# A change to a kernel

A Trainium2 kernel in Tile. Each change is traced through the code before it is run; then its result is given, and at the end why.

## The inputs

From the reference program:

~~~python
D_MODEL = 1024
BATCH = 1
SEQ = 512
DEPTH = 2
N_META = 16
N_MIXERS = 2
SB_HEADS = 16
SB_HEAD_DIM = D_MODEL // SB_HEADS
Q_BLOCK = 128
LRU_WIDTH = D_MODEL
LRU_BLOCKS = 8
LRU_BLOCK_DIM = LRU_WIDTH // LRU_BLOCKS
CONV_WIDTH = 4
LRU_C = 8.0
D_FF = 4 * D_MODEL
EPS = 1e-6
N_SB_LAYERS = (DEPTH + 1) // 2
N_LRU_LAYERS = DEPTH // 2
kernel_name = "hybrid_stickbreak_rglru_meta"
_drawn_inputs = setup_inputs
def setup_inputs(seed: int = 0) -> dict:
    key = jax.random.key(seed)
    ks = jax.random.split(key, 20)
    f32 = jnp.float32
    D = D_MODEL
    def nrm(k, shape, scale):
        return jax.random.normal(k, shape, f32) * scale
    a0 = jax.random.uniform(ks[11], (N_LRU_LAYERS, LRU_WIDTH), f32, 0.9, 0.999)
    return {
        "x": nrm(ks[0], (BATCH, SEQ, D), 1.0),
        "meta_tokens": nrm(ks[1], (N_META, D), 1.0),
        "norm_mix": 1.0 + nrm(ks[2], (DEPTH, D), 0.02),
        "norm_mlp": 1.0 + nrm(ks[3], (DEPTH, D), 0.02),
        "sb_w_qkv": nrm(ks[4], (N_SB_LAYERS, D, 3 * D), D ** -0.5),
        "sb_w_o": nrm(ks[5], (N_SB_LAYERS, D, D), D ** -0.5),
        "lru_w_in": nrm(ks[6], (N_LRU_LAYERS, D, 2 * LRU_WIDTH), D ** -0.5),
        "lru_conv_w": nrm(ks[7], (N_LRU_LAYERS, CONV_WIDTH, LRU_WIDTH), CONV_WIDTH ** -0.5),
        "lru_conv_b": nrm(ks[8], (N_LRU_LAYERS, LRU_WIDTH), 0.01),
        "lru_w_rg": nrm(ks[9], (N_LRU_LAYERS, LRU_BLOCKS, LRU_BLOCK_DIM, LRU_BLOCK_DIM), LRU_BLOCK_DIM ** -0.5),
        "lru_b_rg": nrm(ks[10], (N_LRU_LAYERS, LRU_WIDTH), 0.01),
        "lru_w_ig": nrm(ks[12], (N_LRU_LAYERS, LRU_BLOCKS, LRU_BLOCK_DIM, LRU_BLOCK_DIM), LRU_BLOCK_DIM ** -0.5),
        "lru_b_ig": nrm(ks[13], (N_LRU_LAYERS, LRU_WIDTH), 0.01),
        "lru_lambda": jnp.log(a0) - jnp.log1p(-a0),
        "lru_w_out": nrm(ks[14], (N_LRU_LAYERS, LRU_WIDTH, D), LRU_WIDTH ** -0.5),
        "mlp_w_up": nrm(ks[15], (DEPTH, D, D_FF), D ** -0.5),
        "mlp_w_down": nrm(ks[16], (DEPTH, D_FF, D), D_FF ** -0.5),
        "norm_final": 1.0 + nrm(ks[17], (D,), 0.02),
    }
def setup_inputs(seed=0):
    import zlib
    import numpy as np
    out = dict(_drawn_inputs(seed))
    spreads = {}
    factors = {'norm_mix': 3.06,
     'lru_conv_b': 26.629,
     'lru_b_rg': 149.399,
     'lru_b_ig': 78.94,
     'norm_final': 23.411,
     'norm_mlp': 4.435}
    for name, (base, spread) in spreads.items():
        noise = np.random.default_rng([zlib.crc32(name.encode()), seed]).standard_normal(out[name].shape)
        drawn = base * np.exp(spread * noise) if base else spread * noise
        out[name] = __import__('jax').numpy.asarray(drawn.astype(out[name].dtype))
    for name, factor in factors.items():
        out[name] = (out[name] * factor).astype(out[name].dtype)
    return out
~~~

## The kernel

This version passes the check below. Parts that the changes do not touch are left out, as marked.

~~~python
from contextlib import ExitStack
import concourse.bass as bass
import concourse.tile as tile
from concourse import mybir
from concourse._compat import with_exitstack
F32 = mybir.dt.float32
F32R = mybir.dt.float32r
AF = mybir.ActivationFunctionType
ALU = mybir.AluOpType
PSUM = bass.MemoryType.PSUM
P = 128
KC = 8
NM = 16
S = 512
T = NM + S
HT = T // 2
# ... lines 17 to 20 left out
ALL = ((0, HT), (HT, HT))
REAL = ((NM, S),)
(V_MIX0, V_MLP0, V_MIX1, V_MLP1, V_FIN) = range(0, 40, 8)
# ... lines 24 to 26 left out
HP = 400
W3, W2, W1, W0 = 304, 272, 400, 512
@with_exitstack
def tile_hybrid_trunk(ctx: ExitStack, tc: tile.TileContext, h0, vec, wqk, wv, wo, wob,
# ... lines 31 to 33 left out
    const = ctx.enter_context(tc.tile_pool(name="const", bufs=1))
    xsp = ctx.enter_context(tc.tile_pool(name="xsp", bufs=1))
    hsp = ctx.enter_context(tc.tile_pool(name="hsp", bufs=2))
    wp = ctx.enter_context(tc.tile_pool(name="wp", bufs=2))
    stp = ctx.enter_context(tc.tile_pool(name="stp", bufs=1))
    def f32(ap):
        return ap.bitcast(F32)
    def split(src, hi, lo, hi_eng=None, lo_eng=None):
        if hi_eng is None or hi_eng is act:
            act.activation(out=hi, in_=src, func=AF.Copy)
        else:
            hi_eng.tensor_copy(out=hi, in_=src)
        (lo_eng or dve).tensor_tensor(out=lo, in0=src, in1=f32(hi), op=ALU.subtract)
    runs = {"set": None, "before": [], "now": []}
    def after(ins, earlier):
        for i in earlier:
            tc.add_manual_dep(ins.ins, i.ins.name,
                              mybir.DependencyInfo(mybir.DependencyClass.NoSync, mybir.DependencyReason.DATA),
                              reason="table set order")
    def table(out, in_, func, tset, **kw):
        if runs["set"] != tset:
            runs["before"], runs["now"], runs["set"] = runs["now"], [], tset
            if tset == "natural_log_exp_and_others":
                pre = act.preload_act_table_set(tset)
                after(pre, runs["before"])
                runs["before"] = [pre]
        ins = act.activation(out=out, in_=in_, func=func, **kw)
        after(ins, runs["before"])
        runs["now"].append(ins)
        return ins
# ... lines 64 to 69 stand in the diff
        lo = wp.tile([P, KC * P], F32R, tag="wlo", name="wlo")
        split(raw[:, :n], hi[:, :n], lo[:, :n], hi_eng, lo_eng)
        return hi, lo
    def mm(o, lhsT, rhs, start, stop):
# ... lines 74 to 89 stand in the diff
    xl = [xsp.tile([P, T], F32R, name=f"xl{c}") for c in range(KC)]
    xs = {"h": xh, "l": xl}
    def xs_write(c, h_c, g0, c0=0):
        xh, xl = xs["h"], xs["l"]
        g = vecs[:, g0 + c:g0 + c + 1]
        act.activation(out=xh[c][:, c0:T], in_=h_c[:, c0:T], func=AF.Copy, scale=g)
        dve.scalar_tensor_tensor(out=xl[c][:, c0:T], in0=h_c[:, c0:T], scalar=g, in1=f32(xh[c][:, c0:T]),
                                 op0=ALU.mult, op1=ALU.subtract)
    ones = const.tile([P, P], F32, name="ones")
    dve.memset(ones, -1.0)
    eps = const.tile([P, 1], F32, name="eps")
    dve.memset(eps, EPS)
    class Norm:
        def __init__(self, c0=0):
            self.c0, self.first = c0, True
            self.acc = stp.tile([P, T], F32, tag="acc", name="acc")
        def add(self, c, h_c):
            c0 = self.c0
            if self.first:
                self.first = False
                act.activation(out=self.acc[:, c0:T], in_=h_c[:, c0:T], func=AF.Square)
            else:
                sq = stp.tile([P, T], F32, tag="sq", name="sq")
                act.activation(out=sq[:, c0:T], in_=h_c[:, c0:T], func=AF.Square)
                dve.tensor_tensor(out=self.acc[:, c0:T], in0=self.acc[:, c0:T], in1=sq[:, c0:T], op=ALU.add)
        def finish(self, ps, cols):
            rstd = stp.tile([P, T], F32, tag="rstd", name="rstd")
            for i, (c0, w) in enumerate(cols):
                pe.matmul(out=ps[i], lhsT=ones, rhs=self.acc[:, c0:c0 + w], start=True, stop=True)
                table(out=rstd[:, c0:c0 + w], in_=ps[i], func=AF.Sqrt, tset=SQRT, scale=-1.0 / (KC * P), bias=eps)
                dve.reciprocal(out=rstd[:, c0:c0 + w], in_=rstd[:, c0:c0 + w])
            return rstd
    cc = const.tile([P, 8], F32, name="cc")
    xs_mlp0 = []
    hs = [None, None]
    def h_chunk(c):
        return hs[c // 4][:, c % 4, :]
    def attention_layer():
        ap_ = ctx_a.enter_context(tc.tile_pool(name="attn", bufs=1))
        gps = ctx_a.enter_context(tc.tile_pool(name="gps", bufs=2, space=PSUM))
        zps = ctx_a.enter_context(tc.tile_pool(name="zps", bufs=4, space=PSUM))
        ops = ctx_a.enter_context(tc.tile_pool(name="ops", bufs=1, space=PSUM))
        def gtile():
            return gps.tile([P, S], F32, tag="g", name="g")
        def ztile():
            return zps.tile([P, S], F32, tag="z", name="z")
# ... lines 136 to 149 stand in the diff
            nrm.add(c, h_chunk(c))
        ident = ap_.tile([P, P], F32R, name="ident")
        ntri = ap_.tile([P, P], F32R, name="ntri")
        nones = ap_.tile([P, P], F32R, name="nones")
        m3 = ap_.tile([P, W3], F32R, name="m3")
        m2 = ap_.tile([P, W2], F32R, name="m2")
        m0 = ap_.tile([P, 256], F32R, name="m0")
        def aff(t, base, mult, step, op, fill):
            pool.affine_select(out=t, in_=t, pattern=[[step, t.shape[1]]], base=base,
                               channel_multiplier=mult, compare_op=op, fill=fill)
        scr = tmp("sp", 7)
        t_ = scr[:, 0:P]
        pool.memset(t_, 1.0)
        aff(t_, 0, 1, -1, ALU.is_equal, 0.0)
# ... lines 164 to 166 left out
        pool.tensor_copy(out=nones, in_=t_)
# ... lines 168 to 171 left out
        aff(t_, NM, -1, 1, ALU.is_gt, NEG)
        pool.tensor_copy(out=m0, in_=t_)
        scr = tmp("sp", 7)
        t_ = scr[:, 0:W2]
        pool.memset(t_, 0.0)
        aff(t_, 0, -1, 1, ALU.is_gt, NEG)
        pool.tensor_copy(out=m2, in_=t_)
        scr = tmp("sp", 7)
        pool.memset(scr[:, 0:W3], 0.0)
        aff(scr[:, 0:256], -112, -1, 1, ALU.is_gt, NEG)
        aff(scr[:, 256:272], 0, -1, 1, ALU.is_gt, NEG)
        aff(scr[:, 272:288], 112, -1, 1, ALU.is_gt, NEG)
        aff(scr[:, 272:288], -112, 1, 0, ALU.is_ge, NEG)
        pool.tensor_copy(out=m3, in_=scr[:, 0:W3])
        win0 = (0, 128, 256, 384, T - P)
        rstd8 = ap_.tile([P, T], F32, name="rstd8")
        rtok = ap_.tile([P, 5], F32, name="rtok")
# ... lines 189 to 205 stand in the diff
                gemm([g[:, 0:n]], [(c0, n)],
                     [(hi[:, k * P:(k + 1) * P], lo[:, k * P:(k + 1) * P], xh[k], xl[k]) for k in range(KC)])
                gs.append(g)
            return gs
        def qk_out(gs, scale):
            t = ap_.tile([P, T], F32, tag="qk32", name="qk32", bufs=2)
            for g, (c0, n) in zip(gs, ALL):
                with tc.high_priority(HP):
                    dve.tensor_tensor(out=t[:, c0:c0 + n], in0=g[:, 0:n], in1=scale[:, c0:c0 + n], op=ALU.mult)
            return t
        lo_h, hi_h = slice(0, 64), slice(64, 128)
        sides = ((lo_h, hi_h), (hi_h, lo_h))
        def put_q(t):
            q = vqp.tile([P, 2, 2, T], F32R, tag="q", name="q")
            for e, (own, oth) in enumerate(sides):
                act.activation(out=q[own, e, 0, :], in_=t[own, :], func=AF.Copy)
                dve.tensor_tensor(out=q[own, e, 1, :], in0=t[own, :], in1=f32(q[own, e, 0, :]), op=ALU.subtract)
                nc.sync.dma_start(out=f32(q[oth, e, :, :]), in_=f32(q[own, e, :, :]))
            return q
        def put_k(t):
            kk = ap_.tile([P, 2, T], F32R, tag="k", name="k", bufs=2)
            for e, (own, oth) in enumerate(sides):
                act.activation(out=kk[own, e, :], in_=t[own, :], func=AF.Copy)
                dve.tensor_tensor(out=kk[oth, e, :], in0=t[own, :], in1=f32(kk[own, e, :]), op=ALU.subtract)
            return kk
        def make_qk(p):
            t = qk_out(qk_mm(p, gtile), rstd8)
            with tc.high_priority(HP):
                q = put_q(t)
# ... lines 235 to 248 stand in the diff
            for k in range(KC):
                mm(pv, xh[k][:, t0:t0 + P], vhi[:, k, :], k == 0, False)
                mm(pv, xl[k][:, t0:t0 + P], vhi[:, k, :], False, False)
                mm(pv, xh[k][:, t0:t0 + P], vlo[:, k, :], False, k == KC - 1)
        def v_out(v2, pv, w):
            pv4 = pv.rearrange("p (a b d) -> p a b d", a=2, b=2)
            r = rtok[:, w:w + 1]
            for e in range(2):
                act.activation(out=v2[:, w, :, 3 * e, :], in_=pv4[:, :, e, :], func=AF.Copy, scale=r)
                dve.scalar_tensor_tensor(out=v2[:, w, :, 1 + e, :], in0=pv4[:, :, e, :], scalar=r,
                                         in1=f32(v2[:, w, :, 3 * e, :]), op0=ALU.mult, op1=ALU.subtract)
        def v2tile():
            return vqp.tile([P, 5, 2, 4, 64], F32R, tag="v2", name="v2")
        def make_v(g):
            with tc.high_priority(HP):
                vw = v_load(g)
            v2 = v2tile()
            for w in range(5):
                gt = gtile()
                v_mm(gt[:, 0:256], w, *vw)
                with tc.high_priority(HP):
                    v_out(v2, gt[:, 0:256], w)
            return v2
        def heads(p, q, kk, v2):
            po = [ops.tile([P, S], F32, tag=f"o{e}", name=f"o{e}") for e in range(2)]
            width = {3: 288, 2: W2, 1: W1, 0: S}
            z, sp, sh, sl = {}, {}, {}, {}
            def vst(w, e):
                return v2[:, w, p % 2, 2 * e:2 * e + 2, :]
            def z_mm(zt, e, t0, c, tok, w, start):
                ks = kk[:, e, t0:t0 + P]
                mm(zt[:, c:c + w], ks, q[:, e, 0, tok:tok + w], start, False)
                mm(zt[:, c:c + w], ks, q[:, e, 1, tok:tok + w], False, False)
            def do_z(t, e):
                zt = z[t, e] = ztile()
                if t == 3:
                    mm(zt[:, 0:W3], ident, m3, True, False)
                    z_mm(zt, e, 384, 0, 272, 256, False)
                    z_mm(zt, e, 0, 256, 0, 16, False)
                    z_mm(zt, e, T - P, 272, 512, 16, False)
                elif t == 2:
                    mm(zt[:, 0:W2], ident, m2, True, False)
                    z_mm(zt, e, 256, 0, 256, W2, False)
                elif t == 1:
                    z_mm(zt, e, 128, 0, 128, W1, True)
                    mm(zt[:, 0:256], ident, m2[:, 0:256], False, False)
                else:
                    z_mm(zt, e, 0, 0, NM, S, True)
                    mm(zt[:, 0:256], ident, m0, False, False)
            def two(src, w, htag, ltag, bufs, hi_eng, lo_eng):
                h_, l_ = tmp(htag, bufs, F32R), tmp(ltag, bufs, F32R)
                split(src[:, 0:w], h_[:, 0:w], l_[:, 0:w], hi_eng, lo_eng)
                return h_, l_
            def do_soft(t, e):
                w, zt = width[t], z[t, e]
                a = sp[t, e] = tmp("sp", 7)
                act.activation(out=a[:, 0:w], in_=zt[:, 0:w], func=AF.Abs)
                table(out=a[:, 0:w], in_=a[:, 0:w], func=AF.Exp, tset=LNEXP, scale=-1.0)
                table(out=a[:, 0:w], in_=a[:, 0:w], func=AF.Ln, tset=LNEXP, bias=1.0)
                dve.scalar_tensor_tensor(out=a[:, 0:w], in0=zt[:, 0:w], scalar=0.0, in1=a[:, 0:w],
                                         op0=ALU.max, op1=ALU.add)
                sh[t, e], sl[t, e] = two(a, w, "sh", "sl", 4, dve, dve)
            def do_s(t, e):
                w, zt = width[t], z[t, e]
# ... lines 313 to 324 stand in the diff
                else:
                    c = 128 if t == 1 else 112
                    wr = width[t + 1]
                    for x in two(sp[t + 1, e], wr, "rh", "rl", 2, dve, dve):
                        mm(zt[:, c:c + wr], nones, x[:, 0:wr], False, False)
                    if t == 1:
                        r = sp[1, e]
                        pool.tensor_tensor(out=r[:, 128:W1], in0=r[:, 128:W1], in1=sp[2, e][:, 0:W2], op=ALU.add)
            def do_o(t, e):
                w, zt = width[t], z[t, e]
                x = tmp("x", 2)
                table(out=x[:, 0:w], in_=zt[:, 0:w], func=AF.Exp, tset=LNEXP)
                ws = two(x, w, "wh", "wl", 2, act, pool)
                if t == 3:
                    for i, x in enumerate(ws):
                        mm(po[e][:, 256:512], vst(3, e), x[:, 0:256], i == 0, False)
                    for x in ws:
                        mm(po[e][:, 496:512], vst(4, e), x[:, 272:288], False, False)
                    for x in ws:
                        mm(zt[:, 288:304], vst(0, e), x[:, 256:272], False, False)
                    own, oth = sides[e]
                    m = ap_.tile([P, NM], F32, tag="om", name="om", bufs=2)
                    act.activation(out=m[own, :], in_=zt[oth, 288:304], func=AF.Copy)
                    dve.tensor_tensor(out=o[own, p, 0:NM], in0=zt[own, 288:304], in1=m[own, :], op=ALU.add)
# ... lines 349 to 361 left out
            for e, (own, oth) in enumerate(sides):
                m = tmp("x", 2)
                act.activation(out=m[own, :], in_=po[e][oth, :], func=AF.Copy)
                dve.tensor_tensor(out=o[own, p, NM:T], in0=po[e][own, :], in1=m[own, :], op=ALU.add)
        def decay():
            lam = vecs[:, V_LAM:V_LAM + 8]
            e1 = ap_.tile([P, 8], F32, name="e1")
            s1 = ap_.tile([P, 8], F32, name="s1")
            s2 = ap_.tile([P, 8], F32, name="s2")
            pl = ap_.tile([P, 8], F32, name="pl")
            act.activation(out=e1, in_=lam, func=AF.Abs)
            table(out=e1, in_=e1, func=AF.Exp, tset=LNEXP, scale=-1.0)
            dve.tensor_scalar_add(out=s1, in0=e1, scalar1=2.0)
            dve.reciprocal(out=s1, in_=s1)
            dve.tensor_tensor(out=s1, in0=s1, in1=e1, op=ALU.mult)
            dve.tensor_tensor(out=s2, in0=s1, in1=s1, op=ALU.mult)
            dve.memset(pl, 1.0 / 19.0)
            for j in range(17, 0, -2):
                dve.tensor_tensor(out=pl, in0=pl, in1=s2, op=ALU.mult)
                dve.tensor_scalar_add(out=pl, in0=pl, scalar1=1.0 / j)
            dve.tensor_tensor(out=pl, in0=pl, in1=s1, op=ALU.mult)
            dve.tensor_scalar(out=s2, in0=lam, scalar1=-1.0, scalar2=0.0, op0=ALU.mult, op1=ALU.max)
# ... lines 384 to 399 stand in the diff
        gt = gtile()
        v_mm(gt[:, 0:256], 4, *vw)
# ... lines 402 to 408 stand in the diff
                if p % 2 == 1:
                    v2 = make_v((p + 1) // 2)
# ... lines 411 to 422 stand in the diff
        def residual(m):
            xr = ap_.tile([P, T], F32, tag="qk32", name="xr", bufs=2)
            nc.sync.dma_start(out=xr, in_=h0[:, m, :])
            if m % 4 == 0:
# ... lines 427 to 435 stand in the diff
        x4 = [vqp.tile([P, 4, T], F32R, tag=t, name="x4") for t in ("v2", "v2", "q", "q")]
        xs_mlp0.append([x4[c // 4][:, c % 4, :] for c in range(KC)])
        xs_mlp0.append([x4[2 + c // 4][:, c % 4, :] for c in range(KC)])
        xs["h"], xs["l"] = xs_mlp0
# ... lines 440 to 450 stand in the diff
        c0a = cols[0][0]
        nb = len(cols)
        cw = cols[0][1]
        with ExitStack() as c2:
            hp = c2.enter_context(tc.tile_pool(name="hid", bufs=1))
# ... lines 456 to 464 stand in the diff
                for f in range(16):
                    hi, lo = load_unit(wup[l, 16 * half + f])
# ... lines 467 to 472 stand in the diff
                        dve.scalar_tensor_tensor(out=t3[:, i, :], in0=g[:, i, 0:cw], scalar=0.0, in1=r3[:, i, :],
                                                 op0=ALU.max, op1=ALU.mult)
                    r = hp.tile([P, T], F32, tag="r", name="r", bufs=2)
                    act.activation(out=hh[f][:, c0a:T], in_=t[:, c0a:T], func=AF.Square)
                    act.activation(out=r[:, c0a:T], in_=t[:, c0a:T], func=AF.Square)
                    dve.tensor_tensor(out=hl[f][:, c0a:T], in0=r[:, c0a:T], in1=f32(hh[f][:, c0a:T]),
                                      op=ALU.subtract)
                for m in range(KC):
                    us = [load_unit(wdn[l, half, m, j]) for j in range(2)]
                    g = gtile()
                    gemm([g[:, i, 0:w] for i, (_, w) in enumerate(cols)], cols,
                         [(us[k // 8][0][:, (k % 8) * P:(k % 8 + 1) * P], us[k // 8][1][:, (k % 8) * P:(k % 8 + 1) * P],
                           hh[k], hl[k]) for k in range(16)])
                    h3 = h_chunk(m)[:, c0a:T].rearrange("p (b w) -> p b w", b=nb)
                    dve.tensor_tensor(out=h3, in0=g[:, 0:nb, 0:cw], in1=h3, op=ALU.add)
                    if half == 1:
                        done(m, h_chunk(m))
    def mixer(nrm):
        with ExitStack() as c2:
            mp = c2.enter_context(tc.tile_pool(name="mix", bufs=1))
            gps = c2.enter_context(tc.tile_pool(name="xps", bufs=4, space=PSUM))
            def gtile():
                return gps.tile([P, 2, S], F32, tag="g", name="g")
            def gz(g):
                return [g[:, i, 0:HT] for i in range(2)]
            gw = []
            for src, nm in ((wrg, "rg"), (wig, "ig")):
                raw = wp.tile([P, KC * P], F32, tag="raw", name="raw", bufs=3)
                nc.sync.dma_start(out=raw, in_=src)
                hi = mp.tile([P, KC, P], F32R, name=f"{nm}h")
                lo = mp.tile([P, KC, P], F32R, name=f"{nm}l")
# ... lines 504 to 523 stand in the diff
                                  op0=ALU.mult, op1=ALU.add)
# ... lines 525 to 532 stand in the diff
                r = mp.tile([P, T], F32, tag=f"r{n}", name=f"r{n}")
                i_ = mp.tile([P, T], F32, tag=f"i{n}", name=f"i{n}")
                for (wh_, wl_), dst, vb in ((gw[0], r, V_BR), (gw[1], i_, V_BI)):
                    g = gtile()
                    gemm(gz(g), ALL, [(wh_[:, n, :], wl_[:, n, :], uh, ul)])
                    table(out=dst.rearrange("p (b w) -> p b w", b=2), in_=g[:, :, 0:HT], func=AF.Sigmoid,
                          tset=SIG, bias=vecs[:, vb + n:vb + n + 1])
# ... lines 540 to 552 stand in the diff
                c_ = cc[:, n:n + 1]
                table(out=th, in_=rs[n], func=AF.Tanh, tset=EXP, scale=c_)
                table(out=rs[n], in_=rs[n], func=AF.Exp, tset=EXP, scale=c_)
                ths.append(th)
            for n in range(KC):
                t = mp.tile([P, T], F32, tag="sq2", name="sq2", bufs=2)
                act.activation(out=t, in_=rs[n], func=AF.Square)
# ... lines 560 to 578 stand in the diff
                split(y, h_, l_)
                yh.append(h_)
                yl.append(l_)
            nrm2 = Norm(NM)
            for m in range(KC):
                hi, lo = load_unit(wout[m])
                g = gtile()
                gemm([g[:, 0, :]], ((0, S),),
                     [(hi[:, k * P:(k + 1) * P], lo[:, k * P:(k + 1) * P], yh[k], yl[k]) for k in range(KC)])
                hc = h_chunk(m)[:, NM:T]
                dve.tensor_tensor(out=hc, in0=g[:, 0, :], in1=hc, op=ALU.add)
                xs_write(m, h_chunk(m), V_MLP1, NM)
                nrm2.add(m, h_chunk(m))
        return nrm2
    with ExitStack() as ctx_v:
        vqp = ctx_v.enter_context(tc.tile_pool(name="vqp", bufs=2))
        with ExitStack() as ctx_a:
            nrm = attention_layer()
        nrm1 = Norm()
        def done0(c, h_c):
            xs_write(c, h_c, V_MIX1)
            nrm1.add(c, h_c)
# ... lines 601 to 617 stand in the diff
    def feat(a):
        return a.reshape(-1, P).T
    def units(w):
        k, m = w.shape
        return w.reshape(k // P, P, m // P, P).transpose(2, 1, 0, 3).reshape(m // P, P, k)
    h0 = np.concatenate([g["meta_tokens"], g["x"][0]], axis=0)
    h0 = h0.reshape(T, KC, P).transpose(2, 1, 0)
    nm, nl = g["norm_mix"], g["norm_mlp"]
    vec = np.concatenate(
# ... lines 627 to 639 stand in the diff
def build(arrays_in):
    import numpy as _np
    import concourse.bacc as _bacc
    import concourse.tile as _tile
    from concourse import mybir as _mybir
    nc = _bacc.Bacc("TRN2", target_bir_lowering=False, num_devices=1)
    arrays, args = {}, []
    for name, a in arrays_in.items():
        a = _np.ascontiguousarray(a)
        arrays[f"in_{name}_dram"] = a
        args.append(nc.dram_tensor(f"in_{name}_dram", a.shape, _mybir.dt.from_np(a.dtype), kind="ExternalInput").ap())
    args.append(nc.dram_tensor("out_0_dram", (P, KC, S), F32, kind="ExternalOutput").ap())
# ... lines 652 to 654 left out
def kernel(**inputs):
# ... lines 656 to 659 left out
    return o.transpose(2, 1, 0).reshape(1, S, KC * P)
~~~

## The check

Each version is built for the chip and then run in the instruction-level simulator with its race detector on. The run must end, and the outputs must be finite and agree with the reference within bounds. A version can fail by a data race, a semaphore race, a deadlock, NaN or inf, wrong values, a read of memory that it has not written, or a refusal by the build. The simulator fills memory that was never written with NaN and refuses most reads of bytes that still belong to an earlier tile. Tile gives a tile its slot at its first write; tiles of one tag take their slots in the order in which the code first writes them, while other ready work may be reordered; a deadlock over slots is found when the kernel is built.

## Change 1, to the kernel above

~~~diff
--- before.py
+++ after.py
@@ -64,6 +64,9 @@
     LNEXP, EXP, SIG, SQRT, GELU = ("natural_log_exp_and_others", "exp_and_others", "sigmoid_and_others",
                                    "sqrt_and_others", "gelu_apprx_tanh_and_others")
     def load_unit(src, lo_eng=None, hi_eng=None, n=KC * P):
+        with tc.high_priority(HP):
+            return load_unit_(src, lo_eng, hi_eng, n)
+    def load_unit_(src, lo_eng, hi_eng, n):
         raw = wp.tile([P, KC * P], F32, tag="raw", name="raw", bufs=3)
         nc.sync.dma_start(out=raw[:, :n], in_=src)
         hi = wp.tile([P, KC * P], F32R, tag="whi", name="whi")
@@ -74,16 +77,17 @@
         pe.matmul(out=o, lhsT=lhsT, rhs=rhs, start=start, stop=stop, skip_group_check=True)
     def gemm(outs, cols, ks, first=True, last=True):
         n = len(ks)
-        parts = [(i, j) for i in range(len(cols)) for j in range(n - 1)]
-        parts += [(i, n - 1) for i in range(len(cols))]
-        for i, j in parts:
+        ci = range(len(cols))
+        parts = [(i, j, "h") for i in ci for j in range(n - 1)] + [(i, j, "l") for i in ci for j in range(n - 1)]
+        parts += [(i, n - 1, x) for i in ci for x in "hl"]
+        for i, j, x in parts:
             whi, wlo, xhi, xlo = ks[j]
             c0, w = cols[i]
-            s = first and j == 0
-            e = last and j == n - 1
-            mm(outs[i], whi, xhi[:, c0:c0 + w], s, False)
-            mm(outs[i], whi, xlo[:, c0:c0 + w], False, False)
-            mm(outs[i], wlo, xhi[:, c0:c0 + w], False, e)
+            if x == "h":
+                mm(outs[i], whi, xhi[:, c0:c0 + w], first and j == 0, False)
+                mm(outs[i], whi, xlo[:, c0:c0 + w], False, False)
+            else:
+                mm(outs[i], wlo, xhi[:, c0:c0 + w], False, last and j == n - 1)
     vecs = const.tile([P, NV], F32, name="vecs")
     nc.sync.dma_start(out=vecs, in_=vec)
     xh = [xsp.tile([P, T], F32R, name=f"xh{c}") for c in range(KC)]
@@ -136,14 +140,14 @@
         def tmp(tag, bufs, dtype=F32):
             return ap_.tile([P, S], dtype, tag=tag, name=tag, bufs=bufs)
         raw = wp.tile([P, KC * P], F32, tag="raw", name="raw", bufs=3)
-        nc.sync.dma_start(out=raw, in_=wqk[0])
+        w_first = (wp.tile([P, KC * P], F32R, tag="whi", name="whi"), wp.tile([P, KC * P], F32R, tag="wlo", name="wlo"))
         for c in range(KC):
             if c % 4 == 0:
                 hs[c // 4] = hsp.tile([P, 4, T], F32, tag="hs", name="hs")
+                half = slice(c * P, (c + 4) * P)
+                nc.sync.dma_start(out=raw[:, half], in_=wqk[0][:, half])
+                split(raw[:, half], w_first[0][:, half], w_first[1][:, half])
             nc.sync.dma_start(out=h_chunk(c), in_=h0[:, c, :])
-        w_first = (wp.tile([P, KC * P], F32R, tag="whi", name="whi"), wp.tile([P, KC * P], F32R, tag="wlo", name="wlo"))
-        split(raw, *w_first)
-        for c in range(KC):
             xs_write(c, h_chunk(c), V_MIX0)
         nrm = Norm()
         for c in range(KC):
@@ -189,17 +193,16 @@
         st = {}
         def first_norm():
             po = [ops.tile([P, S], F32, tag=f"o{e}", name=f"o{e}") for e in range(2)]
+            pt = gtile()
             for w, t0 in enumerate(win0):
-                pe.matmul(out=po[0][:, 300 + w:301 + w], lhsT=nrm.acc[:, t0:t0 + P], rhs=ones[:, 0:1],
-                          start=True, stop=True)
-            table(out=rtok, in_=po[0][:, 300:305], func=AF.Sqrt, tset=SQRT, scale=-1.0 / (KC * P), bias=eps)
+                pe.matmul(out=pt[:, w:w + 1], lhsT=nrm.acc[:, t0:t0 + P], rhs=ones[:, 0:1], start=True, stop=True)
+            table(out=rtok, in_=pt[:, 0:5], func=AF.Sqrt, tset=SQRT, scale=-1.0 / (KC * P), bias=eps)
             dve.reciprocal(out=rtok, in_=rtok)
             st["rstd"] = nrm.finish([t[:, 0:HT] for t in po], ALL)
             dve.tensor_scalar_mul(out=rstd8, in0=st["rstd"], scalar1=0.125)
         o = ap_.tile([P, KC, T], F32, name="o")
         def qk_mm(m, new, w=None):
-            with tc.high_priority(HP):
-                hi, lo = w or load_unit(wqk[m], lo_eng=pool)
+            hi, lo = w or load_unit(wqk[m], lo_eng=pool)
             gs = []
             for c0, n in ALL:
                 g = new()
@@ -235,14 +238,14 @@
             t = qk_out(qk_mm(KC + p, gtile), st["rstd"])
             with tc.high_priority(HP):
                 return q, put_k(t)
-        def v_load(g):
+        def v_load(g, lo_eng=None):
             vhi = hsp.tile([P, KC, 256], F32R, tag="hs", name="vhi")
             vlo = hsp.tile([P, KC, 256], F32R, tag="hs", name="vlo")
             for j in range(2):
                 raw = wp.tile([P, KC * P], F32, tag="raw", name="raw", bufs=3)
                 nc.sync.dma_start(out=raw, in_=wv[g, j])
                 r3 = raw.rearrange("p (k n) -> p k n", n=256)
-                split(r3, vhi[:, 4 * j:4 * j + 4, :], vlo[:, 4 * j:4 * j + 4, :], lo_eng=pool)
+                split(r3, vhi[:, 4 * j:4 * j + 4, :], vlo[:, 4 * j:4 * j + 4, :], lo_eng=lo_eng or pool)
             return vhi, vlo
         def v_mm(pv, w, vhi, vlo):
             t0 = win0[w]
@@ -313,12 +316,11 @@
                 for x in (sh[t, e], sl[t, e]):
                     mm(zt[:, 0:w], ntri, x[:, 0:w], False, False)
                 if t == 3:
-                    for x in (sh[t, e], sl[t, e]):
-                        mm(zt[:, 240:256], nones, x[:, 272:288], False, False)
+                    mm(zt[:, 240:256], ones, sp[t, e][:, 272:288], False, False)
                 elif t == 2:
                     for x in (sh[3, e], sl[3, e]):
                         mm(zt[:, 16:W2], nones, x[:, 0:256], False, False)
-                        mm(zt[:, 256:272], nones, x[:, 272:288], False, False)
+                    mm(zt[:, 256:272], ones, sp[3, e][:, 272:288], False, False)
                     r, r3 = sp[2, e], sp[3, e]
                     pool.tensor_tensor(out=r[:, 16:W2], in0=r[:, 16:W2], in1=r3[:, 0:256], op=ALU.add)
                     pool.tensor_tensor(out=r[:, 256:W2], in0=r[:, 256:W2], in1=r3[:, 272:288], op=ALU.add)
@@ -384,16 +386,18 @@
             dve.scalar_tensor_tensor(out=cc, in0=pl, scalar=2.0, in1=s2, op0=ALU.mult, op1=ALU.add)
             dve.tensor_scalar_mul(out=cc, in0=cc, scalar1=-8.0)
         gq = qk_mm(0, ztile, w_first)
-        gk = qk_mm(KC, ztile)
-        vw = v_load(0)
+        gk = qk_mm(KC, ztile, load_unit_(wqk[KC], pool, None, KC * P))
+        vw = v_load(0, dve)
         pvs = []
         for w in range(4):
             if w % 2 == 0:
                 gt = gtile()
             pvs.append(gt[:, 256 * (w % 2):256 * (w % 2) + 256])
             v_mm(pvs[w], w, *vw)
-        first_norm()
-        qk = (put_q(qk_out(gq, rstd8)), put_k(qk_out(gk, st["rstd"])))
+        with tc.high_priority(1000):
+            first_norm()
+        with tc.high_priority(HP):
+            qk = (put_q(qk_out(gq, rstd8)), put_k(qk_out(gk, st["rstd"])))
         v2 = v2tile()
         for w in range(4):
             v_out(v2, pvs[w], w)
@@ -402,7 +406,7 @@
         v_out(v2, gt[:, 0:256], 4)
         for p in range(KC):
             heads(p, *qk, v2)
-            if p == 0:
+            if p == 4:
                 decay()
             if p + 1 < KC:
                 qk = make_qk(p + 1)
@@ -411,12 +415,12 @@
         NA = 4
         def o_split(c):
             split(o[:, c, :], xh[c], xl[c])
-        for c in range(KC - 1):
-            o_split(c)
-        def proj(m, ks, res, w):
-            gs = []
+        with tc.high_priority(HP):
+            for c in range(KC - 2):
+                o_split(c)
+        def proj(m, ks, res, w, new=gtile):
             for c0, n in ALL:
-                g = gtile()
+                g = new()
                 gemm([g[:, 0:n]], [(c0, n)], [(w[0][:, j * P:(j + 1) * P], w[1][:, j * P:(j + 1) * P], xh[k], xl[k])
                                               for j, k in ks])
                 dve.tensor_tensor(out=h_chunk(m)[:, c0:c0 + n], in0=g[:, 0:n], in1=res[:, c0:c0 + n], op=ALU.add)
@@ -427,9 +431,14 @@
                 hs[m // 4] = hsp.tile([P, 4, T], F32, tag="hs", name="hs")
             return xr
         for m in range(NA):
-            proj(m, [(k, k) for k in range(7)], residual(m), load_unit(wo[m]))
+            proj(m, [(k, k) for k in range(6)], residual(m), load_unit(wo[m], lo_eng=pool))
+        o_split(6)
         o_split(7)
-        wl_ = load_unit(wob)
+        raw = wp.tile([P, KC * P], F32, tag="raw", name="raw", bufs=3)
+        nc.sync.dma_start(out=raw, in_=wob)
+        wl_ = [ap_.tile([P, 2, T], F32R, tag="k", name="wb", bufs=2).rearrange("p a t -> p (a t)")[:, 0:KC * P]
+               for _ in range(2)]
+        split(raw, *wl_)
         nrm = Norm()
         def fin(m):
             nrm.add(m, h_chunk(m))
@@ -440,11 +449,12 @@
         def final(m):
             xs_write(m, h_chunk(m), V_MLP0)
             nrm.add(m, h_chunk(m))
-        for m in range(NA):
-            proj(m, [(m, 7)], h_chunk(m), wl_)
+        for m in (4, 5, 0, 1, 6, 2, 3, 7):
+            if m < NA:
+                proj(m, [(2 * m, 6), (2 * m + 1, 7)], h_chunk(m), wl_)
+            else:
+                proj(m, [(k, k) for k in range(8)], residual(m), load_unit(wo[m], lo_eng=pool), ztile)
             final(m)
-            proj(m + NA, [(k, k) for k in range(8)], residual(m + NA), load_unit(wo[m + NA]))
-            final(m + NA)
         xs["h"], xs["l"] = xh, xl
         return nrm
     def mlp(l, cols, nrm, done, xh, xl):
@@ -456,9 +466,7 @@
             gps = c2.enter_context(tc.tile_pool(name="mps", bufs=4, space=PSUM))
             def gtile():
                 return gps.tile([P, 2, S], F32, tag="g", name="g")
-            g = gtile()
-            rstd = nrm.finish([g[:, i, 0:w] for i, (_, w) in enumerate(cols)], cols)
-            r3 = rstd[:, c0a:T].rearrange("p (b w) -> p b w", b=nb)
+            r3 = None
             hh = [hp.tile([P, T], F32R, name=f"hh{f}") for f in range(16)]
             hl = [hp.tile([P, T], F32R, name=f"hl{f}") for f in range(16)]
             for half in range(2):
@@ -467,6 +475,10 @@
                     g = gtile()
                     gemm([g[:, i, 0:w] for i, (_, w) in enumerate(cols)], cols,
                          [(hi[:, k * P:(k + 1) * P], lo[:, k * P:(k + 1) * P], xh[k], xl[k]) for k in range(KC)])
+                    if r3 is None:
+                        gs = gtile()
+                        rstd = nrm.finish([gs[:, i, 0:w] for i, (_, w) in enumerate(cols)], cols)
+                        r3 = rstd[:, c0a:T].rearrange("p (b w) -> p b w", b=nb)
                     t = hp.tile([P, T], F32, tag="t", name="t", bufs=2)
                     t3 = t[:, c0a:T].rearrange("p (b w) -> p b w", b=nb)
                     for i in range(nb):
@@ -504,20 +516,22 @@
                 r3 = raw.rearrange("p (k n) -> p k n", n=P)
                 split(r3, hi, lo)
                 gw.append((hi, lo))
-            g = gtile()
-            rstd = nrm.finish(gz(g), ALL)
-            r3 = rstd.rearrange("p (b w) -> p b w", b=2)
             rs, is_ = [], []
+            st = {}
             def rec_mm(n):
                 hi, lo = load_unit(win[KC + n])
                 g = gtile()
                 gemm(gz(g), ALL,
                      [(hi[:, k * P:(k + 1) * P], lo[:, k * P:(k + 1) * P], xh[k], xl[k]) for k in range(KC)])
+                if n == 0:
+                    gs = gtile()
+                    st["rstd"] = nrm.finish(gz(gs), ALL)
+                r3 = st["rstd"].rearrange("p (b w) -> p b w", b=2)
                 rec = mp.tile([P, 3 + T], F32, tag="rec", name="rec", bufs=2)
                 dve.memset(rec[:, 0:3], 0.0)
                 dve.tensor_tensor(out=rec[:, 3:].rearrange("p (b w) -> p b w", b=2), in0=g[:, :, 0:HT], in1=r3,
                                   op=ALU.mult)
-                u = mp.tile([P, T], F32, tag="u", name="u", bufs=3)
+                u = mp.tile([P, T], F32, tag="u", name="u", bufs=4)
                 def cw(j):
                     return vecs[:, V_CW + 8 * j + n:V_CW + 8 * j + n + 1]
                 dve.tensor_scalar(out=u, in0=rec[:, 0:T], scalar1=cw(0), scalar2=vecs[:, V_CB + n:V_CB + n + 1],
@@ -525,8 +539,8 @@
                 for j in range(1, 4):
                     dve.scalar_tensor_tensor(out=u, in0=rec[:, j:j + T], scalar=cw(j), in1=u,
                                              op0=ALU.mult, op1=ALU.add)
-                uh = mp.tile([P, T], F32R, tag="uh", name="uh", bufs=2)
-                ul = mp.tile([P, T], F32R, tag="ul", name="ul", bufs=2)
+                uh = mp.tile([P, T], F32R, tag="uh", name="uh", bufs=3)
+                ul = mp.tile([P, T], F32R, tag="ul", name="ul", bufs=3)
                 split(u, uh, ul)
                 return u, uh, ul
             def gates(n, u, uh, ul):
@@ -540,13 +554,22 @@
                 pool.tensor_tensor(out=i_, in0=i_, in1=u, op=ALU.mult)
                 rs.append(r)
                 is_.append(i_)
-            pend = None
+            pend = []
             for n in range(KC):
-                new = rec_mm(n)
-                if pend:
-                    gates(n - 1, *pend)
-                pend = new
-            gates(KC - 1, *pend)
+                pend.append(rec_mm(n))
+                if n >= 2:
+                    gates(n - 2, *pend[n - 2])
+            def gate_mm(m):
+                hi, lo = load_unit(win[m], lo_eng=pool)
+                g = gtile()
+                gemm([g[:, 0, :]], REAL,
+                     [(hi[:, k * P:(k + 1) * P], lo[:, k * P:(k + 1) * P], xh[k], xl[k]) for k in range(KC)])
+                gi = mp.tile([P, S], F32, tag="gi", name="gi", bufs=KC)
+                dve.tensor_tensor(out=gi, in0=g[:, 0, :], in1=st["rstd"][:, NM:T], op=ALU.mult)
+                return gi
+            gates(KC - 2, *pend[KC - 2])
+            gis = [gate_mm(0)]
+            gates(KC - 1, *pend[KC - 1])
             ths = []
             for n in range(KC):
                 th = mp.tile([P, T], F32, name=f"th{n}")
@@ -560,19 +583,16 @@
                 dve.scalar_tensor_tensor(out=ths[n], in0=t, scalar=1.0, in1=ths[n], op0=ALU.add, op1=ALU.mult)
             for n in range(KC):
                 table(out=ths[n], in_=ths[n], func=AF.Sqrt, tset=SQRT, scale=-1.0)
-                dve.tensor_tensor(out=is_[n], in0=ths[n], in1=is_[n], op=ALU.mult)
+                pool.tensor_tensor(out=is_[n], in0=ths[n], in1=is_[n], op=ALU.mult)
                 dve.tensor_tensor_scan(out=ths[n], data0=rs[n], data1=is_[n], initial=0.0,
                                        op0=ALU.mult, op1=ALU.add)
             yh, yl = [], []
             for m in range(KC):
-                hi, lo = load_unit(win[m])
-                g = gtile()
-                gemm([g[:, 0, :]], REAL,
-                     [(hi[:, k * P:(k + 1) * P], lo[:, k * P:(k + 1) * P], xh[k], xl[k]) for k in range(KC)])
-                gi = mp.tile([P, S], F32, tag="gi", name="gi", bufs=KC)
-                dve.tensor_tensor(out=gi, in0=g[:, 0, :], in1=rstd[:, NM:T], op=ALU.mult)
+                if m:
+                    gis.append(gate_mm(m))
+                gi = gis[m]
                 table(out=gi, in_=gi, func=AF.Gelu_apprx_tanh, tset=GELU)
-                y = mp.tile([P, S], F32, tag="u", name="y", bufs=3)
+                y = mp.tile([P, S], F32, tag="u", name="y", bufs=4)
                 dve.tensor_tensor(out=y, in0=gi, in1=ths[m][:, NM:T], op=ALU.mult)
                 h_ = mp.tile([P, S], F32R, tag=f"r{m}", name=f"yh{m}")
                 l_ = mp.tile([P, S], F32R, tag=f"i{m}", name=f"yl{m}")
@@ -601,17 +621,44 @@
         mlp(0, ALL, nrm, done0, *xs_mlp0)
     nrm = mixer(nrm1)
     nrm3 = Norm(NM)
-    mlp(1, REAL, nrm, nrm3.add, xh, xl)
     with ExitStack() as c2:
+        fin = c2.enter_context(tc.tile_pool(name="fin", bufs=1))
+        hg = [fin.tile([P, S], F32, name=f"hg{c}") for c in range(KC)]
+        identf = fin.tile([P, P], F32, name="identf")
+        pool.memset(identf, 1.0)
+        pool.affine_select(out=identf, in_=identf, pattern=[[-1, P]], base=0, channel_multiplier=1,
+                           compare_op=ALU.is_equal, fill=0.0)
+        sq7 = fin.tile([P, T], F32, name="sq7")
+        def done1(c, h_c):
+            if c < KC - 1:
+                nrm3.add(c, h_c)
+            else:
+                act.activation(out=sq7[:, NM:T], in_=h_c[:, NM:T], func=AF.Square)
+            act.activation(out=hg[c], in_=h_c[:, NM:T], func=AF.Copy, scale=vecs[:, V_FIN + c:V_FIN + c + 1])
+        mlp(1, REAL, nrm, done1, xh, xl)
         fps = c2.enter_context(tc.tile_pool(name="fps", bufs=1, space=PSUM))
-        fin = c2.enter_context(tc.tile_pool(name="fin", bufs=4))
+        pt = fps.tile([P, S], F32, name="pt")
         ps = fps.tile([P, S], F32, name="ps")
-        rstd = nrm3.finish([ps], REAL)
-        for c in range(KC):
-            y = fin.tile([P, S], F32, tag="y", name="y")
-            dve.scalar_tensor_tensor(out=y, in0=h_chunk(c)[:, NM:T], scalar=vecs[:, V_FIN + c:V_FIN + c + 1],
-                                     in1=rstd[:, NM:T], op0=ALU.mult, op1=ALU.mult)
-            nc.sync.dma_start(out=out[:, c, :], in_=y)
+        rt = fin.tile([P, 4], F32, name="rt")
+        dg = fin.tile([P, 4, P], F32, name="dg")
+        for i, a in enumerate((nrm3.acc, sq7)):
+            for w in range(4):
+                mm(pt[:, w:w + 1], a[:, NM + w * P:NM + (w + 1) * P], ones[:, 0:1], i == 0 and w == 0, i == 1)
+        table(out=rt, in_=pt[:, 0:4], func=AF.Sqrt, tset=SQRT, scale=-1.0 / (KC * P), bias=eps)
+        dve.reciprocal(out=rt, in_=rt)
+        for w in range(4):
+            dve.tensor_scalar(out=dg[:, w, :], in0=identf, scalar1=rt[:, w:w + 1], scalar2=-1.0,
+                              op0=ALU.mult, op1=ALU.mult)
+            pe.matmul(out=ps[:, w * P:(w + 1) * P], lhsT=ones, rhs=dg[:, w, :], start=(w == 0), stop=True,
+                      skip_group_check=True)
+        rb = fin.tile([P, S], F32, name="rb")
+        act.activation(out=rb, in_=ps, func=AF.Copy)
+        for c in (0, 5, 1, 2, 6, 3, 4, 7):
+            if c < 5:
+                dve.tensor_tensor(out=hg[c], in0=ps, in1=hg[c], op=ALU.mult)
+            else:
+                pool.tensor_tensor(out=hg[c], in0=rb, in1=hg[c], op=ALU.mult)
+            (nc.sync if c < 5 else act).dma_start(out=out[:, c, :], in_=hg[c])
 def _layout(inputs):
     import numpy as np
     g = {k: np.asarray(v) for k, v in inputs.items()}
@@ -627,13 +674,13 @@
         [feat(nm[0]), feat(nl[0]), feat(nm[1]), feat(nl[1]), feat(g["norm_final"])]
         + [feat(g["lru_conv_w"][0, j]) for j in range(4)]
         + [feat(g[n][0]) for n in ("lru_conv_b", "lru_b_rg", "lru_b_ig", "lru_lambda")], axis=1)
+    d = KC * P
     wqkv, wo = g["sb_w_qkv"][0], g["sb_w_o"][0]
-    d = KC * P
     wv = wqkv[:, 2 * d:].reshape(2, 4, P, 4, 256).transpose(3, 0, 2, 1, 4).reshape(4, 2, P, d)
     up, dn = g["mlp_w_up"], g["mlp_w_down"]
     wdn = dn.reshape(2, 2, 2, KC, P, KC, P).transpose(0, 1, 5, 2, 4, 3, 6).reshape(2, 2, KC, 2, P, d)
     return dict(
-        h0=h0, vec=vec, wqk=units(wqkv[:, :2 * d]), wv=wv, wo=units(wo), wob=wo[7 * P:],
+        h0=h0, vec=vec, wqk=units(wqkv[:, :2 * d]), wv=wv, wo=units(wo), wob=wo[6 * P:, :4 * P].reshape(2, P, 4, P).transpose(1, 2, 0, 3).reshape(P, d),
         win=units(g["lru_w_in"][0]),
         wrg=g["lru_w_rg"][0].transpose(1, 0, 2).reshape(P, d), wig=g["lru_w_ig"][0].transpose(1, 0, 2).reshape(P, d),
         wout=units(g["lru_w_out"][0]), wup=np.stack([units(up[0]), units(up[1])]), wdn=wdn)
~~~

### Trace

1. The hunks, in diff order.
   - `load_unit`: wraps its body in priority HP. `gemm`: moves the `wlo` matmuls after the `whi` ones.
   - Attention start: `wqk[0]` arrives in halves, each split into `w_first`.
   - `first_norm`: token sums go to a new PSUM tile `pt = gtile()` (tag "g") instead of columns 300:305 of `po[0]`.
   - `qk_mm`, `v_load`: engine and priority arguments.
   - `do_s`: columns 272:288 use fp32 `ones` and `sp` instead of `nones` with the split pair.
   - Attention prologue: `first_norm()` at priority 1000; `decay` moves to p == 4.
   - Projection: 6 + 2 split of k, `wob` tiles in tag "k", new m order, `ztile` for full units.
   - MLP and mixer: norm finish moves after the first gemm; "u" 4 buffers, "uh"/"ul" 3; `gate_mm` hoisted; one multiply goes to pool.
   - Tail: `hg`, `sq7`, `pt`, `ps`, `dg`, `rb`, two issuing queues. `_layout`: `wob` repacked.

2. `gemm` with n = 8 and two column sets. The order is i=0 j=0..6 "h", i=1 j=0..6 "h", then the "l" entries, then j=7 as h, l per column set. The start flag falls on the first "h" with j == 0 of each i, and stop on the "l" with j == 7, last for that i. For n = 1 (gates), both ranges over n - 1 are empty and h, l run in order. For n = 2 (the `wob` remainder), j = 0 h, j = 0 l, j = 1 h, j = 1 l. The same three products per k are summed, so this is sound.

3. `w_first` halves: c = 0 loads and splits columns 0:512, c = 4 columns 512:1024. All 1024 columns are written before `qk_mm(0, ztile, w_first)` reads them. Tags "whi" and "wlo" have two slots; `w_first` and the `wqk[KC]` unit take them.

4. `first_norm` slots. The pool is `gps = ... tile_pool(name="gps", bufs=2, space=PSUM)`, and `gtile` always uses tag "g". PSUM has 8 banks: gps 2, zps 4, ops o0 and o1, so all 8 are taken and "g" has exactly two.
   In the prologue `gq` and `gk` use `ztile`: four z tiles, no g. Then the loop over w:
   - w = 0: g#1, columns 0:256, `v_mm(pvs[0], ...)`;
   - w = 1: g#1, columns 256:512;
   - w = 2: g#2, columns 0:256;
   - w = 3: g#2, columns 256:512.
   Both slots are now occupied. `first_norm()` then makes `pt = gtile()`, which is g#3, first written by `pe.matmul(out=pt[:, w:w + 1], ...)`.

5. Who frees g#1 or g#2 before that matmul? Their only other accessors are in the later loop `for w in range(4): v_out(v2, pvs[w], w)`. A tile is released after all of its accessors, so g#1 needs `v_out` at w = 0 and w = 1. Inside, `r = rtok[:, w:w + 1]` is the scale of the ScalarE copy and the scalar of the VectorE op.
   `rtok` is written by `table(out=rtok, in_=pt[:, 0:5], ...)` and `dve.reciprocal(out=rtok, in_=rtok)`, both inside `first_norm`, both after the pt matmuls. No earlier write of `rtok` is printed, and an earlier one would not free the slot, because `v_out` depends on the latest write.
   The chain is: pt matmul waits for a "g" slot; the slot waits for `v_out(0)` and `v_out(1)`; those wait for `rtok`; `rtok` waits for the pt matmul. That is a cycle.

6. Can `tc.high_priority(1000)` put pt ahead of g#1 or g#2? If pt were first written before g#2, its reader `table` would release it and everything would proceed. But tiles of one tag are first written in code order, and `v_mm` writes g#1 and g#2 in the lines above `first_norm()`. Priority can advance other ready work, not the first write of the third tile in a tag. The old code avoided this: its sums went to `po[0][:, 300:305]`, in tag "o0", with no claim on "g". The cycle stands under the stated order.

7. `do_s`: `ones` is memset to -1.0 in fp32, and `sp` is fp32, so both operands agree in dtype. `sp[3, e]` is never overwritten by the pool adds, which write `sp[2, e]` and `sp[1, e]`. The lines filling `nones` are partly left out, but it is subtracting in the same role.

8. Projection. `wob` is `wo[6 * P:, :4 * P]` arranged as (p, m, j, col), so unit 2m + j is row block 6 + j of column block m; `proj(m, [(2 * m, 6), (2 * m + 1, 7)], ...)` matches. The "k" tile holds 2·528 = 1056 elements, above 1024. m = 4 comes first of 4..7, so `residual(4)` creates `hs[1]` before `h_chunk(5)` is used.

9. MLP and mixer. `mps` has 4 buffers of two banks; g plus gs uses two of them, and `finish` reads gs and `acc`, not g, so no cycle arises there. In the mixer, `rec_mm(n)` runs with n - 1 and n - 2 unread: three live "uh"/"ul", matching 3. Space at the mixer: xsp 33,792 + hsp 16,896 + wp 28,672 + stp 6,336 + const about 1,300, plus mix about 113,200, is near 200,200 of about 212,800 bytes; that fits.

10. Tail. In `pt`, the single start at i = 0, w = 0 clears the bank's written bits, as the Trainium skill's PSUM page states; columns 1..3 then overwrite, and i = 1 adds. `ps` is (-1)·(-rt) broadcast, the right sign. Pool reads `rb` in SBUF, not PSUM, so its operand is legal.

11. Weighing. The cycle of steps 4 to 6 is met on every schedule that keeps first writes of tag "g" in code order, and it is found when the kernel is built, before any value is computed. Nothing else traced shows a fault. The remaining doubt is whether the raised priority could let pt's first write pass g#2. The forecast is a deadlock over the two "g" slots.

Verdict before the run: it deadlocks (chance of passing: 10 in 100).

### Result

The version deadlocked.

~~~text
DeadlockException: Deadlock detected!
Tile g_425 (needed by I-426, InstMatmult from kernel.py::198) is waiting for a slot of tag 'g' (without tag= or offset=, a tile's tag is its name) of pool 'gps' (bufs=2); all of that tag's slots are held by g_325, g_374.
Tile whi_1142 (needed by I-1144, InstActivation from kernel.py::43) is waiting for a slot of tag 'whi' (without tag= or offset=, a tile's tag is its name) of pool 'wp' (bufs=2); all of that tag's slots are held by whi_760, whi_826.
Tile raw_1276 (needed by I-1277, InstDMACopy from kernel.py::246) is waiting for a slot of tag 'raw' (without tag= or offset=, a tile's tag is its name) of pool 'wp' (bufs=3); all of that tag's slots are held by raw_1140, raw_1206, raw_1272.
Tile vhi_1270 (needed by I-1274, InstActivation from kernel.py::43) is waiting for a slot of tag 'hs' of pool 'hsp' (bufs=2); all of that tag's slots are held by vhi_315, vlo_316.
Tile z_559 (needed by I-560, InstMatmult from kernel.py::77) is waiting for a slot of tag 'z' (without tag= or offset=, a tile's tag is its name) of pool 'zps' (bufs=4); all of that tag's slots are held by z_507, z_515, z_523, z_527.
If the tiles on a line above must be live at the same time, raise bufs= for their tag or give some of them another tag.
  line 704, in kernel: nc, arrays = build(_layout(inputs))
  line 699, in build: with _tile.TileContext(nc, schedule_with_timeline_sim=True) as tc:
~~~

## Trying a fix

Steps 4 to 6 found this fault. The message's `g_425` is `pt`, and `g_325` and `g_374` are the prologue tiles of `v_mm` that fill tag 'g' with bufs=2 until `v_out` reads `rtok`. Calling `first_norm()` before that loop gives `pt` its slot first and keeps it off `po[0]`.

~~~diff
--- before.py
+++ after.py
@@ -389,4 +389,6 @@
         gk = qk_mm(KC, ztile, load_unit_(wqk[KC], pool, None, KC * P))
         vw = v_load(0, dve)
+        with tc.high_priority(1000):
+            first_norm()
         pvs = []
         for w in range(4):
@@ -395,6 +397,4 @@
             pvs.append(gt[:, 256 * (w % 2):256 * (w % 2) + 256])
             v_mm(pvs[w], w, *vw)
-        with tc.high_priority(1000):
-            first_norm()
         with tc.high_priority(HP):
             qk = (put_q(qk_out(gq, rstd8)), put_k(qk_out(gk, st["rstd"])))
~~~

`pt` takes the first of two "g" slots and needs only `nrm.acc` and `ones`. Its Sqrt reader frees it, so the two value tiles can both be live, and their `v_out` readers then find `rtok` ready. The fifth window waits only for those readers. PSUM stays at 8 banks and no table call changes its order. The remaining risk is a later fault in the projection, mixer or tail that the deadlock hid; the counts recounted there close. Chance of passing: 82 in 100.

The patched version passed the check.

The run confirms that the cycle is gone; the patched version was not run on a chip. The patch cures the fault and keeps `pt` in its own bank. It gives up an overlap: the first `v_mm` now comes after the first matmul into `pt`, hence waits for `nrm.acc`, and the tile of w = 2 waits for the Sqrt that reads `pt`. Columns 300:305 of `po[0]`, as before the change, are another place. No run tested the later hunks alone.

## Why change 1 failed

The deciding rule is the check's statement that tiles of one tag are first written in code order; the priority of 1000 does not lift a third tile past the second. The kernel before the change kept these sums in `po[0][:, 300:305]`, outside tag "g". The build stops while the instructions are being ordered, so no program exists and nothing reaches a chip.

The trace in hindsight. The forecast was right. Step 5 decided it, with the slot count of step 4. Recounted: the eight banks as 2 + 4 + 2 and the `2·528 = 1056` elements hold. Step 9 puts const too high: `vecs` (13 groups of 8 columns), `ones`, `eps` and `cc` take about 1,000 bytes, not 1,300. The mixer sum is then about 199,800 bytes, still below about 212,800, so its conclusion that the tiles fit holds. The result settles the doubt that step 11 left over step 6: the raised priority did not let `pt` be written ahead of the second value tile. Step 7 rests partly on left-out lines for the value of `nones`. Steps 7 to 10 found no second fault, and the patched version, which keeps those lines, passed.

To carry over. When a change gives a value its own tile from a rotating tag, count the tiles of that tag still unread there and check whether their readers depend on the new tile's result. Raised priority does not reorder first writes within one tag.
